# A change to a kernel

A Trainium2 kernel in Tile for eight cores. Each change is traced through the code before it is run; then its result is given, and at the end why.

## The inputs

From the reference program:

~~~python
D_MODEL = 1024
BATCH = 1
SEQ = 1024
DEPTH = 1
D_ATTN = D_MODEL // 2
HEAD_DIM_A = 64
N_HEADS_A = D_ATTN // HEAD_DIM_A
DILATED_BRANCHES = ((128, 1), (512, 4), (2048, 16))
BAND_BLOCK = 128
D_MLSTM = D_MODEL // 2
N_HEADS_M = 4
HEAD_DIM_M = D_MLSTM // N_HEADS_M
CONV_WIDTH = 4
MLSTM_CHUNK = 128
D_MIX = D_ATTN + D_MLSTM
PROJ_WIDTHS = (D_ATTN, D_ATTN, D_ATTN, D_MLSTM, D_MLSTM, D_MLSTM, N_HEADS_M, N_HEADS_M)
N_EXPERTS = 32
TOP_K = 4
D_EXPERT = D_MODEL
SWIGLU_LIMIT = 7.0
SWIGLU_ALPHA = 1.702
MOE_BLOCK = 128
DEEPNORM_ALPHA = (2 * DEPTH) ** 0.25
DEEPNORM_BETA = (8 * DEPTH) ** -0.25
LN_EPS = 1e-5
RMS_EPS = 1e-6
kernel_name = "hymba_dilated_mlstm_moe_deepnorm"
~~~

The reference program's inputs, by name, type and shape, before any split over the cores:

~~~text
x: bfloat16 [1, 1024, 1024]
w_in: bfloat16 [1, 1024, 3080]
conv_w: bfloat16 [1, 4, 512]
conv_b: bfloat16 [1, 512]
w_mq: bfloat16 [1, 4, 128, 128]
w_mk: bfloat16 [1, 4, 128, 128]
b_igate: bfloat16 [1, 4]
b_fgate: bfloat16 [1, 4]
mnorm_g: bfloat16 [1, 512]
w_out: bfloat16 [1, 1024, 1024]
ln1_g: bfloat16 [1, 1024]
ln1_b: bfloat16 [1, 1024]
w_router: bfloat16 [1, 1024, 32]
b_router: bfloat16 [1, 32]
w_gate: bfloat16 [1, 32, 1024, 1024]
b_gate: bfloat16 [1, 32, 1024]
w_up: bfloat16 [1, 32, 1024, 1024]
b_up: bfloat16 [1, 32, 1024]
w_down: bfloat16 [1, 32, 1024, 1024]
b_down: bfloat16 [1, 32, 1024]
ln2_g: bfloat16 [1, 1024]
ln2_b: bfloat16 [1, 1024]
~~~

## The kernel

This version passes the check below. Parts that the changes do not touch are left out, as marked.

~~~python
import numpy as np
import concourse.bass as bass
from concourse import mybir
from concourse.replica_groups import PhysicalAddress, get_dma_mask_from_physical, logical_to_physical_core_id
BF = mybir.dt.bfloat16
F32 = mybir.dt.float32
U32 = mybir.dt.uint32
I32 = mybir.dt.int32
CAP = 256
SYNC = mybir.DependencyInfo(mybir.DependencyClass.Sync, mybir.DependencyReason.SCHED_ONLY)
ALU = mybir.AluOpType
ACT = mybir.ActivationFunctionType
# ... lines 13 to 67 left out
def kernel(tc, ins, outs):
# ... lines 69 to 74 left out
    ypart = [nc.dram_tensor(f"ypart{i}", [1280, 512], BF) for i in range(2)]
# ... lines 76 to 78 left out
    pid = nc.partition_id()
    hd = pid // 2
# ... lines 81 to 83 left out
    with tc.sbuf_pool(name="wpool", bufs=4) as wpool, tc.sbuf_pool(name="keep", bufs=1) as keep, tc.sbuf_pool(name="b16", bufs=2) as b16p:
# ... lines 85 to 88 left out
        def ps(dt=F32, shape=None):
            return psp.tile(shape or [128, 512], dt, name="ps", tag="ps")
# ... lines 91 to 110 left out
        tri_f = cf[:, 128:256]
        ones_f = cf[:, 256:384]
# ... lines 113 to 122 left out
        cols = keep.tile([128, 128], F32, name="cols")
# ... lines 124 to 131 left out
        mx_ = mix.__enter__()
# ... lines 133 to 139 left out
        s2p = s2c.__enter__()
        def b2t(shape, name):
            return b2p.tile(shape, BF, name=name, tag="b2")
# ... lines 143 to 145 left out
        zt = b2t([128, 1024], "zt")
# ... lines 147 to 156 left out
        xT = b16p.tile([128, 8, 1024], BF, name="xT", tag="b16")
        ws = mx_.tile([128, 8, 392], BF, name="ws")
        def wcol(c0, n, o):
            src = w_in[0, :, bass.ds(c0, n)].rearrange("(k p) c -> p k c", p=128)
# ... lines 161 to 171 left out
        for o, nm, k in ((0, "b_gate", 32), (32, "b_up", 32), (64, "b_down", 32), (96, "mnorm_g", 4), (100, "ln1_g", 8), (108, "ln1_b", 8),
                         (116, "conv_w", 4), (120, "conv_b", 1)):
            src = ins[nm][0]
            if len(src.shape) == 2:
                src = src.rearrange("a b -> (a b)")
            nc.scalar.dma_start(out=rows[o:o + k, :], in_=src.rearrange("(k p) -> k p", p=128))
        big = mx_.tile([128, 2], BF, name="big")
# ... lines 179 to 187 left out
        wom = mx_.tile([128, 8, 512], BF, name="wom")
# ... lines 189 to 199 left out
        def proj(o, n, h):
            p = ps()
            for d in range(8):
                nc.tensor.matmul(p[0:n, :], ws[:, d, o:o + n], xT[:, d, 512 * h:512 * h + 512], start=d == 0, stop=d == 7)
            return p
        xm = b2t([128, 1028], "xm")
        nc.vector.memset(xm[:, 0:4], 0.0)
        dg = mx_.tile([128, 4, 128], BF, name="dg")
# ... lines 208 to 218 left out
        qT = b2t([65, 1024], "qT")
        kT = b2t([65, 1024], "kT")
        nc.gpsimd.memset(kT[64:65, :], -1.0)
        nc.gpsimd.memset(qT[64:65, :], 0.0)
        def qkproj(h):
            p = proj(0, 128, h)
            nc.scalar.copy(qT[0:64, 512 * h:512 * h + 512], p[0:64, :])
            nc.vector.tensor_copy(kT[0:64, 512 * h:512 * h + 512], p[64:128, :])
        mxs = mx_.tile([128, 24], BF, name="mxs")
        def s4(tl, r, b0, n):
            return tl[:, bass.ds(r + 512 * b0, n, step=4)]
        def s8(tl, b):
            return tl[:, bass.ds(b, 128, step=8)]
        def score(o, q, k, mask, first):
            nc.tensor.matmul(o, idb, mask, start=first, stop=False, skip_group_check=True)
            nc.tensor.matmul(o, q, k, start=False, stop=True, skip_group_check=True)
        def p1_local(g):
            p = ps(F32, [128, 2, 256])
            for i in range(2):
                b = 2 * g + i
                qb = qT[:, 128 * b:128 * b + 128]
                if b == 0:
                    score(p[:, i, 128:256], qb, kT[:, 0:128], m_cur, True)
                else:
                    score(p[:, i, :], qb, kT[:, 128 * b - 128:128 * b + 128], m_prev_cur, i == 0)
            if g == 0:
                nc.vector.reduce_max(mxs[:, 0:1], p[:, 0, 128:256], axis=AX.X)
                nc.vector.reduce_max(mxs[:, 1:2], p[:, 1, :], axis=AX.X)
            else:
                nc.vector.reduce_max(mxs[:, 2 * g:2 * g + 2], p[:], axis=AX.X)
        def p1_four():
            p = ps(F32, [128, 4, 128])
# ... lines 251 to 253 left out
        def p1_four2(g):
            p = ps(F32, [128, 2, 256])
# ... lines 256 to 259 left out
        def p1_eight(g):
            p = ps(F32, [128, 4, 128])
            for i in range(4):
                b = 4 * g + i
                score(p[:, i, :], s8(qT, b), s8(kT, b), m_blk, i == 0)
            nc.vector.reduce_max(mxs[:, 16 + 4 * g:20 + 4 * g], p[:], axis=AX.X)
        keep_busy(3, xs[:, 3])
        qkproj(0)
# ... lines 268 to 291 stand in the diff
        for tl, nm in ((g1, "ln1_g"), (b1, "ln1_b"), (g2, "ln2_g"), (b2, "ln2_b")):
            nc.sync.dma_start(out=tl[:], in_=ins[nm][0].partition_broadcast(128))
        wts = {}
        def load_w(i, pool, halves=(0, 1)):
            e, nm = i // 3, ("w_gate", "w_up", "w_down")[i % 3]
            if (e, nm) not in wts:
                wts[e, nm] = pool.tile([128, 8, 1024], BF, name="wt", tag="b16" if pool is b16p else "wt")
            return [nc.sync.dma_start(out=wts[e, nm][:, 4 * hf:4 * hf + 4, :],
                                      in_=ins[nm][0, e, 512 * hf:512 * hf + 512, :].rearrange("(k p) c -> p k c", p=128)) for hf in halves]
        for i in range(4):
# ... lines 302 to 323 stand in the diff
            nc.scalar.copy(vT[:, 512 * h:512 * h + 512], p[:])
        va = mx_.tile([128, 3, 8, 128], BF, name="va")
        vm = b2t([128, 8, 128], "vm")
        nc.gpsimd.memset(va[:, :, :, 64:128], 1.0)
        nc.gpsimd.memset(vm[:, :, 64:128], 1.0)
        def vtok():
            p1 = ps(BF, [128, 8, 128])
            for t in range(8):
                nc.tensor.transpose(p1[:, t, :], vT[:, 128 * t:128 * t + 128], idb)
            nc.scalar.copy(va[:, 0, :, 0:64], p1[:, :, 0:64])
            nc.scalar.copy(vm[:, :, 0:64], p1[:, :, 64:128])
            p2 = ps(BF, [128, 2, 8, 64])
            for r in range(4):
                for b in range(2):
                    nc.tensor.transpose(p2[:, 0, 2 * r + b, :], vT[0:64, bass.ds(r + 512 * b, 128, step=4)], idb[0:64, 0:64])
            for b in range(8):
                nc.tensor.transpose(p2[:, 1, b, :], vT[0:64, bass.ds(b, 128, step=8)], idb[0:64, 0:64])
            nc.scalar.copy(va[:, 1:3, :, 0:64], p2[:])
        Bb = mx_.tile([128, 8, 128], F32, name="Bb")
        negm = mx_.tile([64, 8, 128], F32, name="negm")
        Bend = mx_.tile([128, 8], F32, name="Bend")
        wcol_ = mx_.tile([128, 8], F32, name="wcol_")
# ... lines 346 to 354 stand in the diff
            pbb, pGb = bcs[h]
            carry = Bb[:, 3, 127:128] if h else zer[:]
            nc.vector.tensor_tensor_scan(Bb[:, 4 * h:4 * h + 4, :].rearrange("p c t -> p (c t)"), pbb[:].rearrange("p c t -> p (c t)"),
# ... lines 358 to 363 stand in the diff
            for h in range(2):
                Xh = s2p.tile([128, 4, 128], F32, name="X", tag="s2")
                Rh = s2p.tile([128, 4, 128], F32, name="R", tag="s2")
                for c in range(4):
                    nc.vector.scalar_tensor_tensor(Xh[:, c, :], mTf, bj[:, 4 * h + c:4 * h + c + 1], Bb[:, 4 * h + c, :], ALU.add, ALU.subtract)
                c0 = 1 if h == 0 else 0
                nc.gpsimd.tensor_tensor(Rh[:, c0:4, :], Bend[:, 4 * h + c0 - 1:4 * h + 3].unsqueeze(2).to_broadcast([128, 4 - c0, 128]), Bb[:, 4 * h + c0:4 * h + 4, :], ALU.subtract)
                Xs.append(Xh)
# ... lines 372 to 408 stand in the diff
        nc.vector.tensor_tensor(rh3[:], mxs[:, 16:24].unsqueeze(2).to_broadcast([128, 8, 8]), own3.unsqueeze(1).to_broadcast([128, 8, 8]), ALU.mult)
        pmx = ps(F32, [128, 2, 8])
        for r in range(4):
            for b in range(2):
# ... lines 413 to 418 stand in the diff
        nc.vector.tensor_tensor(mtb[:], mt[:], pmx[:, 1, :], ALU.max)
        for h in range(2):
            p = ps()
            for b in range(4):
                nc.tensor.matmul(p[0:1, 128 * b:128 * b + 128], mtb[:, 4 * h + b:4 * h + b + 1], idb, start=b == 0, stop=b == 3, skip_group_check=True)
            (nc.scalar.copy if h else nc.vector.tensor_copy)(qT[64:65, 512 * h:512 * h + 512], p[0:1, :])
        po = [pop.tile([128, 512], F32, name=f"po{h}", tag="po") for h in range(2)]
        opened = [True, True]
        def pv(h, o, vt, pt):
            nc.tensor.matmul(o, vt, pt, start=opened[h], stop=False, skip_group_check=True)
            opened[h] = False
        units = []
        for b in range(8):
            n = 256 if b < 7 else 128
            units.append((kT[:, 128 * b:128 * b + 128], qT[:, 128 * b:128 * b + n], mT_cur_next[:, 0:n], va[:, 0, b, :],
                          [(128 * b + 128 * i, 1) for i in range(n // 128)], n))
        for b in range(8):
            units.append((s8(kT, b), s8(qT, b), mT_blk, va[:, 2, b, :], b, 128))
        for r in range(4):
            for b in range(2):
                n = 256 if b == 0 else 128
                units.append((s4(kT, r, b, 128), s4(qT, r, b, n), mT_cur_next[:, 0:n], va[:, 1, 2 * r + b, :],
# ... lines 441 to 443 left out
        for u in units:
            if tot + u[5] > 512:
                groups.append((cur, tot))
                cur, tot = [], 0
            cur.append((u, tot))
            tot += u[5]
        groups.append((cur, tot))
        def p2_group(cur, tot):
            p = ps()
# ... lines 453 to 455 left out
            nc.scalar.activation(pt[:, 0:tot], p[:, 0:tot], ACT.Exp, scale=0.125)
            for (kk, qq, mm, vt, outsl, n), off in cur:
                if isinstance(outsl, int):
                    for h in range(2):
                        pv(h, po[h][:, bass.ds(outsl, 64, step=8)], vt, pt[:, off + 64 * h:off + 64 * h + 64])
                else:
                    for i, (s0, stp) in enumerate(outsl):
                        pv(s0 // 512, po[s0 // 512][:, bass.ds(s0 % 512, 128, step=stp)], vt, pt[:, off + 128 * i:off + 128 * i + 128])
        qm = b2t([128, 1024], "qm")
        km = b2t([128, 1024], "km")
        kt = b2t([128, 8, 128], "kt")
        def qkm(h):
            hs = slice(512 * h, 512 * h + 512)
            p = ps()
            nc.tensor.matmul(p[:], wmqk[:, 0, :], xcT[:, hs], start=True, stop=True)
            nc.scalar.mul(qm[:, hs], p[:], 128.0 ** -0.5)
            p = ps()
            nc.tensor.matmul(p[:], wmqk[:, 1, :], xcT[:, hs], start=True, stop=True)
            nc.vector.tensor_copy(km[:, hs], p[:])
            p = ps(F32, [128, 4, 128])
# ... lines 476 to 501 stand in the diff
            p = ps(F32, [128, 4, 128])
            for c in range(4 * h, min(7, 4 * h + 4)):
                nc.tensor.matmul(p[:, c % 4, :], kt[:, c, :], vw[:, c, :], start=c % 4 == 0, stop=True, skip_group_check=True)
            for c in range(4 * h, min(7, 4 * h + 4)):
                if c == 0:
                    nc.vector.tensor_copy(C[:, 1, :], p[:, 0, :])
                else:
                    nc.vector.scalar_tensor_tensor(C[:, c + 1, :], C[:, c, :], dcol[:, c:c + 1], p[:, c % 4, :], ALU.mult, ALU.add)
        nc.gpsimd.tensor_copy(Cb[:, 1:8], C[:, 1:8])
        qs = b2t([128, 8, 128], "qs")
        nc.vector.tensor_tensor(qs[:, 1:8], rq[:, 1:8], qm[:].rearrange("p (c t) -> p c t", c=8)[:, 1:8], ALU.mult)
        PT = b2t([128, 8, 128], "PT")
        for h in range(2):
            p = ps(F32, [128, 4, 128])
            for c in range(4 * h, 4 * h + 4):
                nc.tensor.matmul(p[:, c % 4, :], km[:, 128 * c:128 * c + 128], qm[:, 128 * c:128 * c + 128], start=c % 4 == 0, stop=True, skip_group_check=True)
            nc.vector.tensor_tensor(PT[:, 4 * h:4 * h + 4], p[:], E[:, 4 * h:4 * h + 4], ALU.mult)
        gb_wr = mx_.tile([128, 8, 64], F32, name="gb_wr")
        gwr = gb_wr[:, :, 0:32]
        nc.gpsimd.tensor_tensor(gwr, wr[:], g1c.unsqueeze(2).to_broadcast([128, 8, 32]), ALU.mult)
        nc.gpsimd.tensor_tensor(gb_wr[:, :, 32:64], wr[:], b1c.unsqueeze(2).to_broadcast([128, 8, 32]), ALU.mult)
        pgb = ps(F32, [128, 64])
        for d in range(8):
            nc.tensor.matmul(pgb[:], ones_f, gb_wr[:, d, :], start=d == 0, stop=d == 7)
# ... lines 526 to 528 left out
        nc.vector.tensor_tensor(cbr[:], pgb[:, 32:64], brt[:], ALU.add)
        snd = b2t([128, 1024], "snd")
        for h in range(2):
            hs = slice(512 * h, 512 * h + 512)
            p = ps(F32, [128, 4, 128])
            for c in range(4 * h, 4 * h + 4):
                nc.tensor.matmul(p[:, c % 4, :], vm[:, c, :], PT[:, c, :], start=c % 4 == 0, stop=c == 0, skip_group_check=True)
                if c:
                    nc.tensor.matmul(p[:, c % 4, :], Cb[:, c, :], qs[:, c, :], start=False, stop=True, skip_group_check=True)
            pv_ = p[:].rearrange("p c t -> p (c t)")
            dn = s2p.tile([64, 512], F32, name="dn", tag="s2")
            nc.scalar.activation(dn[:], pv_[64:128], ACT.Abs)
            nc.scalar.activation(dn[:], dn[:], ACT.Ln, bias=eps30[:])
            nc.vector.tensor_tensor(dn[:], dn[:], negm[:].rearrange("p c t -> p (c t)")[:, hs], ALU.max)
            nc.scalar.activation(dn[:], dn[:], ACT.Exp, scale=-1.0)
            nc.vector.tensor_tensor(snd[64:128, hs], pv_[0:64], dn[:], ALU.mult)
        for h in range(2):
            hs = slice(512 * h, 512 * h + 512)
            la = s2p.tile([64, 512], F32, name="la", tag="s2")
            nc.scalar.activation(la[:], po[h][64:128, :], ACT.Ln)
            nc.scalar.activation(la[:], la[:], ACT.Exp, scale=-1.0)
            nc.vector.tensor_tensor(snd[0:64, hs], po[h][0:64, :], la[:], ALU.mult)
        dump("snd", snd[:])
        warm = ps()
        for i in range(5):
            nc.tensor.matmul(warm[:], idb, snd[:, 0:512], start=True, stop=True, skip_group_check=True)
        rcv = b2t([128, 8, 128], "rcv")
        with tc.collective(replica_groups=GROUPS, shared_outs=[rcv[:]], sems=1) as cc:
            inc = cc.remote_dma_broadcast_einops(rcv[:], snd[:].rearrange("p (s t) -> p s t", s=8), remote_sem=cc.sems[0],
                                                 rearrange="R p S t -> S p R t")
            cc.wait_inc(cc.sems[0], inc, acquire=[rcv[:]])
        epsr = mx_.tile([128, 1], F32, name="epsr")
        nc.vector.memset(epsr[:], 1e-6)
# ... lines 562 to 568 stand in the diff
            for i in range(2):
                nc.tensor.matmul(pss[:, h, :], ones_o[64:128, :], sq[64:128, 2 * h + i, :], start=(h == 0 and i == 0), stop=i == 1, skip_group_check=True)
        for i in range(5):
            nc.tensor.matmul(warm[:], idb, rcv[:, 0:4, :], start=True, stop=True, skip_group_check=True)
        rs = b2t([128, 4, 128], "rs")
        rsl = s2p.tile([128, 4, 128], F32, name="rsl", tag="s2")
        nc.scalar.activation(rsl[64:128], pss[64:128], ACT.Ln, bias=epsr[64:128])
        nc.scalar.activation(rs[64:128], rsl[64:128], ACT.Exp, scale=-0.5)
# ... lines 577 to 583 stand in the diff
        hT = f4t([128, 8, 128], "hT")
        z = f4t([128, 1024], "z")
        for h in range(2):
            hs = slice(512 * h, 512 * h + 512)
            py = ps()
            for s in range(8):
                nc.tensor.matmul(py[:], rc2[:, s, :], wo[:, s, hs], start=s == 0, stop=s == 7)
            nc.vector.scalar_tensor_tensor(z[:, hs], xo[:, hs], ALPHA, py[:], ALU.mult, ALU.add)
            nc.vector.bn_stats(st1[:, h, :], z[:, hs])
            pt_ = ps(F32, [128, 4, 128])
# ... lines 594 to 600 stand in the diff
        mv1 = mx_.tile([128, 2], F32, name="mv1")
        nc.vector.bn_aggr(mv1[:], st1[:].rearrange("p a b -> p (a b)"))
        rstd1 = mx_.tile([128, 1], F32, name="rstd1")
        nc.scalar.activation(rstd1[:], mv1[:, 1:2], ACT.Ln, bias=epsl[:])
        nc.scalar.activation(rstd1[:], rstd1[:], ACT.Exp, scale=-0.5)
        nmu = mx_.tile([128, 1], F32, name="nmu")
        nc.vector.tensor_scalar(nmu[:], mv1[:, 0:1], -1.0, None, ALU.mult)
        zg1 = hres
        nc.vector.scalar_tensor_tensor(zg1[:], z[:], mv1[:, 0:1], g1[:], ALU.subtract, ALU.mult)
        lg = mx_.tile([128, 32], F32, name="lg")
        nc.vector.scalar_tensor_tensor(lg[:], cg[:], nmu[:], pl[:], ALU.mult, ALU.add)
        nc.vector.scalar_tensor_tensor(lg[:], lg[:], rstd1[:], cbr[:], ALU.mult, ALU.add)
        for h in range(2):
            hs = slice(512 * h, 512 * h + 512)
            nc.vector.scalar_tensor_tensor(hb[:, hs], zg1[:, hs], rstd1[:], b1[:, hs], ALU.mult, ALU.add)
# ... lines 616 to 618 left out
        nc.vector.tensor_scalar(nm[:], v8[:, 0:1], -1.0, None, ALU.mult)
        ex = mx_.tile([128, 32], F32, name="ex")
        last_exp = nc.scalar.activation(ex[:], lg[:], ACT.Exp, bias=nm[:])
        with tc.issue_after(last_exp.ins):
            nc.scalar.preload_act_table_set("sigmoid_and_others")
        gsum = mx_.tile([128, 1], F32, name="gsum")
        nc.vector.scalar_tensor_tensor(gts[:], lg[:], v8[:, 3:4], ex[:], ALU.is_ge, ALU.mult, accum_out=gsum[:])
        nc.vector.reciprocal(gsum[:], gsum[:])
        last_g = nc.vector.tensor_scalar(gts[:], gts[:], gsum[:], None, ALU.mult)
        with tc.issue_after(last_g.ins):
            nc.vector.scalar_tensor_tensor(hres[:], zg1[:], rstd1[:], b1[:], ALU.mult, ALU.add)
# ... lines 630 to 636 left out
        mix.__exit__(None, None, None)
        poc.__exit__(None, None, None)
        psc.__exit__(None, None, None)
        with tc.sbuf_pool(name="w2", bufs=1) as w2, tc.sbuf_pool(name="moe", bufs=1) as mo, tc.sbuf_pool(name="moe2", bufs=2) as mo2, \
                tc.sbuf_pool(name="sp", bufs=3) as sp, \
# ... lines 642 to 649 stand in the diff
                return lambda j, t: wts[e, ("w_gate", "w_up", "w_down")[j]][:, :, 128 * t:128 * t + 128], lambda j, t: bias3[:, 32 * j + 8 * e + t:32 * j + 8 * e + t + 1]
            gw = mo.tile([128, 8, CAP], BF, name="gw")
            uw = mo.tile([128, 8, CAP], BF, name="uw")
            sw = mo.tile([128, 8, CAP], BF, name="sw")
            yw = mo.tile([128, 8, CAP], BF, name="yw")
# ... lines 655 to 658 left out
            xg = [mo.tile([128, 1024], BF, name=f"xg{k}") for k in range(8)]
            G4 = mo.tile([128, 8, 4], F32, name="G4")
            M4 = mo.tile([128, 8, 4], BF, name="M4")
            pos = mo.tile([128, 8, 4], F32, name="pos")
            gat = mo.tile([128, 8], F32, name="gat")
            ix = mo.tile([128, 8], U32, name="ix")
            acol = mo.tile([128, 8], F32, name="acol")
            cnt = mo.tile([1, 8], I32, name="cnt")
            def slots(S, pidx, e, h, k0):
                for r in range(8):
                    nc.tensor.matmul(pidx, S[:, r, 128 * h:128 * h + 128], V[:, r, e, :], start=(r == 0 and h == 0), stop=r == 7,
                                     skip_group_check=True)
            def index(sx, ixo, gto, ac, n=2):
                nc.vector.tensor_tensor(ac, sx[:, 0:n, 4], slot_neg[:, 0:n], ALU.mult)
                nc.vector.tensor_tensor(ac, ac, sx[:, 0:n, 0], ALU.add)
                nc.vector.tensor_tensor(sx[:, 0:n, 4], sx[:, 0:n, 1], slot_hi[:, 0:n], ALU.add)
                nc.vector.tensor_tensor(ixo, ac, sx[:, 0:n, 4], ALU.add)
                nc.vector.tensor_tensor(gto, sx[:, 0:n, 2], sx[:, 0:n, 3], ALU.add)
            with tc.collective(replica_groups=GROUPS, shared_outs=[gall[:], hall[0:1024, :]], sems=3) as cc:
                i0 = cc.remote_dma_broadcast_einops(hall[0:1024, 0:256], hb[:, 0:256], remote_sem=cc.sems[2], repeat="R p c -> S (R p) c")
                i1 = cc.remote_dma_broadcast_einops(gall[:], gts[:], remote_sem=cc.sems[0], repeat="R p c -> S p R c")
                i2 = cc.remote_dma_broadcast_einops(hall[0:1024, 256:1024], hb[:, 256:1024], remote_sem=cc.sems[1], repeat="R p c -> S (R p) c")
                cc.wait_inc(cc.sems[0], i1, acquire=[gall[:]])
                cc.wait_inc(cc.sems[2], i0, acquire=[hall[0:1024, 0:256]])
# ... lines 683 to 689 stand in the diff
            for r in range(7):
                nc.tensor.matmul(pp[:, r + 1:8, :], ones_b, M4[:, r:r + 1, :].to_broadcast([128, 7 - r, 4]), start=False, stop=r == 6, skip_group_check=True)
            pcn = pst.tile([1, 4], F32, name="pcn", tag="pst")
            for r in range(8):
                nc.tensor.matmul(pcn[:], ones_b[:, 0:1], M4[:, r, :], start=r == 0, stop=r == 7)
            nc.vector.scalar_tensor_tensor(pos[:], pp[:], 1.0, M4[:], ALU.add, ALU.mult)
            nc.vector.tensor_copy(V[:, :, :, 2], G4[:])
            nc.vector.tensor_tensor(V[:, :, :, 3], G4[:], V[:, :, :, 2], ALU.subtract)
# ... lines 698 to 707 left out
            def locate(e, sx):
                sl = slice(2 * e, 2 * e + 2)
# ... lines 710 to 712 left out
            def gather(k):
                return nc.gpsimd.indirect_dma_start(out=xg[k][:], out_offset=None, in_=hall[:, :],
                                                    in_offset=bass.IndirectOffsetOnAxis(ap=ix[:, k:k + 1], axis=0))
            def dyn(ap, rr, eng):
                return ap.shape_from_register(rr[eng]) if rr else ap
            def tr(xs_, both=True):
                xgT = mo2.tile([128, 8, CAP], BF, name="xgT")
                evict = []
                for h, xh in enumerate(xs_):
# ... lines 722 to 724 left out
                    evict.append((xgT[:, :, 128 * h:128 * h + 128], p))
                def finish():
                    for o, p in evict:
                        if both:
                            nc.vector.tensor_copy(o[:, 0:4], p[:, 0:4])
                            nc.scalar.copy(o[:, 4:8], p[:, 4:8])
# ... lines 731 to 733 left out
            def gu(W3, bias, t, xgT, W, rr, pre=(), post=()):
                p = psg.tile([128, 2, CAP], F32, name="pg", tag="psg")
# ... lines 736 to 809 left out
            with tc.If(nmax > CAP):
                with tc.For_i(0, 24, 1) as k:
                    left = nc.values_load(rem[:].rearrange("o a b -> o (a b)")[:, bass.ds(k, 1)], min_val=-1024, max_val=1024,
                                          skip_runtime_bounds_check_because="a count of the 1024 tokens less a multiple of 128 up to 896")
                    with tc.If(left > 0):
# ... lines 815 to 822 left out
                        nc.vector.tensor_scalar(pd_[:], pos[:, :, bass.ds(e, 1)].squeeze(2), blk128[:, bass.ds(k % 6 + 2, 1)], None, ALU.subtract)
                        Vd = mo2.tile([128, 8, 5], BF, name="Vd")
                        nc.vector.tensor_copy(Vd[:], V[:, :, bass.ds(e, 1), :].squeeze(2))
# ... lines 826 to 834 left out
                        nc.gpsimd.indirect_dma_start(out=xf[:], out_offset=None, in_=hall[:, :],
                                                     in_offset=bass.IndirectOffsetOnAxis(ap=ixf[:], axis=0))
                        xt, fx = tr([xf])
                        fx()
                        def wcols(nm, t):
                            return ins[nm][0, bass.ds(e, 1), :, bass.ds(128 * t, 128)].rearrange("o (k p) c -> p (o k) c", p=128)
                        n = 128
                        with tc.For_i(0, 8, 1) as t:
                            w = w2.tile([128, 2, 8, 128], BF, name="wf", tag="wt")
                            p = psg.tile([128, 2, CAP], F32, name="pg", tag="psg")
                            for j, nm in enumerate(("w_gate", "w_up")):
                                nc.sync.dma_start(out=w[:, j], in_=wcols(nm, t), allow_slow_non_contiguous=True)
                                for d in range(8):
                                    nc.tensor.matmul(p[:, j, 0:n], w[:, j, d, :], xt[:, d, 0:n], start=(j == 0 and d == 0), stop=d == 7, skip_group_check=True)
                            g, u, sg = gw[:, 0, 0:n], uw[:, 0, 0:n], gw[:, 1, 0:n]
                            nc.vector.tensor_scalar(g, p[:, 0, 0:n], bd_[:, 0, bass.ds(t, 1)], 7.0, ALU.add, ALU.min)
                            nc.scalar.activation(u, p[:, 1, 0:n], ACT.Identity, bias=bd_[:, 1, bass.ds(t, 1)])
                            nc.scalar.activation(sg, g, ACT.Sigmoid, scale=1.702)
                            nc.vector.tensor_scalar(u, u, -6.0, 8.0, ALU.max, ALU.min)
                            nc.vector.tensor_tensor(u, u, g, ALU.mult)
                            nc.vector.tensor_tensor(sw[:, bass.ds(t, 1), 0:n].squeeze(1), sg, u, ALU.mult)
                        with tc.For_i(0, 8, 1) as t:
                            w = w2.tile([128, 8, 128], BF, name="wf", tag="wt")
# ... lines 858 to 861 left out
                            nc.scalar.activation(yw[:, bass.ds(t, 1), 0:n].squeeze(1), p[:, 0:n], ACT.Identity, bias=bd_[:, 2, bass.ds(t, 1)])
                        for c in range(2):
                            fin(0, c, [(0, gatf[:], ixf[:], xf)])
            def early():
                locate(0, sx0)
                for k in range(2):
                    gather(k)
                S, sx = new_S()
                onehot(1, S, 0, 8)
                find(1, S, sx)()
# ... lines 872 to 880 stand in the diff
                    nc.tensor.matmul(warm[:], idb, S[:, 0:2, :], start=True, stop=True, skip_group_check=True)
                S2, sx2 = new_S()
                onehot(2, S2, 0, 8)
                return S2, sx2
# ... lines 885 to 890 left out
            def extent(e):
# ... lines 892 to 897 left out
                regs.append(rr)
# ... lines 899 to 909 left out
            for e in range(4):
# ... lines 911 to 919 left out
                def last():
                    if e < 3:
                        nxt.extend(tr(xg[2 * e + 2:2 * e + 4], both=False))
# ... lines 923 to 935 left out
            with tc.collective(replica_groups=GROUPS, shared_outs=[rsum[0][:], rsum[1][:]], shared_ins=[ypart[0][:, :], ypart[1][:, :]], sems=2) as cc:
                incs = []
                for c in range(2):
# ... lines 939 to 943 left out
                    incs.append(cc.remote_dma_broadcast_einops(rsum[c][:], ypart[c][0:1024, :], remote_sem=cc.sems[c],
                                                               rearrange="R (S p) c -> S p R c"))
                for c in range(2):
                    cc.wait_inc(cc.sems[c], incs[c], acquire=[rsum[c][:]], acquire_for_writing=[ypart[c][:, :]])
# ... lines 948 to 987 left out
            with tc.collective(replica_groups=GROUPS, shared_outs=[oall_[:]], sems=4) as cc:
                for arm in tc.SwitchCoreId([mybir.EngineType.Pool], n=128):
# ... lines 990 to 992 left out
                    for c in range(2 if rank else 0):
                        cs = slice(512 * c, 512 * c + 512)
                        cc.remote_dma(oall_[:, rank, cs], ob[:, cs], remote_sem=cc.sems[2 * (rank // 4) + c], pid=pa.pnc, routing_id=pa.rid, dma_engine_mask=mask)
                    if rank == 0:
                        for k in range(4):
                            n = 0
                            for r in range(max(1, 4 * (k // 2)), 4 * (k // 2) + 4):
                                src = logical_to_physical_core_id(arm.logical + r, arm.node_id_4)
# ... lines 1001 to 1005 left out
~~~

## The check

Each version is built for the chip and then run in the instruction-level simulator with its race detector on. The run must end, and the outputs must be finite and agree with the reference within bounds. A version can fail by a data race, a semaphore race, a deadlock, NaN or inf, wrong values, a read of memory that it has not written, or a refusal by the build. The simulator fills memory that was never written with NaN and refuses most reads of bytes that still belong to an earlier tile. Tile gives a tile its slot at its first write; tiles of one tag take their slots in the order in which the code first writes them, while other ready work may be reordered; a deadlock over slots is found when the kernel is built.

## Change 1, to the kernel above

~~~diff
--- before.py
+++ after.py
@@ -268,24 +268,8 @@
         for t in range(4, 8):
             xpose(t)
         qkproj(1)
-        p1_local(0)
-        p1_local(1)
         for w in range(4):
             nc.vector.tensor_scalar(dg[:, w, :], idb, cols[:, 116 + w:117 + w], None, ALU.mult)
-        for h in range(2):
-            p = proj(256, 128, h)
-            nc.scalar.copy(xm[:, 4 + 512 * h:516 + 512 * h], p[:])
-            p1_local(2 + h)
-        pg = ps(F32, [128, 8, 8])
-        for t in range(8):
-            for d in range(8):
-                nc.tensor.matmul(pg[:, t, :], xT[:, d, 128 * t:128 * t + 128], ws[:, d, 384:392], start=d == 0, stop=d == 7)
-        gi = mx_.tile([128, 8], F32, name="gi")
-        gf = mx_.tile([128, 8], F32, name="gf")
-        bigf = mx_.tile([128, 2], F32, name="bigf")
-        nc.vector.tensor_copy(bigf[:], big[:])
-        nc.vector.tensor_scalar(gi[:], pg[:, :, bass.ds(hd, 1)].squeeze(2), bigf[:, 0:1], None, ALU.add)
-        nc.vector.tensor_scalar(gf[:], pg[:, :, bass.ds(hd + 4, 1)].squeeze(2), bigf[:, 1:2], None, ALU.add)
         wo = b16p.tile([128, 8, 1024], BF, name="wo", tag="b16")
         nc.sync.dma_start(out=wo[0:64], in_=ins["w_out"][0, 0:512, :].rearrange("(s p) c -> p s c", p=64))
         nc.sync.dma_start(out=wo[64:128], in_=ins["w_out"][0, 512:1024, :].rearrange("(s p) c -> p s c", p=64))
@@ -302,22 +286,52 @@
             load_w(i, wpool)
         zer = mx_.tile([128, 1], F32, name="zer")
         nc.gpsimd.memset(zer[:], 0.0)
-        lf = mx_.tile([128, 8], F32, name="lf")
-        t1 = mx_.tile([128, 8], F32, name="t1")
-        nc.vector.scalar_tensor_tensor(t1[:], gf[:], -1.0, gf[:], ALU.mult, ALU.min)
-        nc.scalar.activation(t1[:], t1[:], ACT.Exp)
-        nc.scalar.activation(t1[:], t1[:], ACT.Ln, bias=1.0)
-        nc.vector.scalar_tensor_tensor(lf[:], gf[:], 0.0, t1[:], ALU.min, ALU.subtract)
-        pG = ps(F32, [128, 8])
-        nc.tensor.matmul(pG[:], tri_f, lf[:], start=True, stop=False, skip_group_check=True)
-        lfp = mx_.tile([128, 8], F32, name="lfp")
-        nc.vector.memset(lfp[:, 0:1], 0.0)
-        nc.vector.tensor_tensor_scan(lfp[:, 1:8], lf[:, 0:7], zer[:].to_broadcast([128, 7]), 0.0, ALU.add, ALU.add)
-        nc.tensor.matmul(pG[:], ones_f, lfp[:], start=False, stop=True, skip_group_check=True)
-        G = mx_.tile([128, 8], F32, name="G")
-        nc.vector.tensor_copy(G[:], pG[:])
-        bj = mx_.tile([128, 8], F32, name="bj")
-        nc.vector.tensor_tensor(bj[:], gi[:], G[:], ALU.subtract)
+        def gates():
+            pg = ps(F32, [128, 8, 8])
+            for t in range(8):
+                for d in range(8):
+                    nc.tensor.matmul(pg[:, t, :], xT[:, d, 128 * t:128 * t + 128], ws[:, d, 384:392], start=d == 0, stop=d == 7)
+            gi = mx_.tile([128, 8], F32, name="gi")
+            gf = mx_.tile([128, 8], F32, name="gf")
+            bigf = mx_.tile([128, 2], F32, name="bigf")
+            nc.vector.tensor_copy(bigf[:], big[:])
+            nc.vector.tensor_scalar(gi[:], pg[:, :, bass.ds(hd, 1)].squeeze(2), bigf[:, 0:1], None, ALU.add)
+            nc.vector.tensor_scalar(gf[:], pg[:, :, bass.ds(hd + 4, 1)].squeeze(2), bigf[:, 1:2], None, ALU.add)
+            lf = mx_.tile([128, 8], F32, name="lf")
+            t1 = mx_.tile([128, 8], F32, name="t1")
+            nc.vector.scalar_tensor_tensor(t1[:], gf[:], -1.0, gf[:], ALU.mult, ALU.min)
+            nc.scalar.activation(t1[:], t1[:], ACT.Exp)
+            nc.scalar.activation(t1[:], t1[:], ACT.Ln, bias=1.0)
+            nc.vector.scalar_tensor_tensor(lf[:], gf[:], 0.0, t1[:], ALU.min, ALU.subtract)
+            return lf, gi, zer
+        def gates2(lf, gi, zer):
+            pG = ps(F32, [128, 8])
+            nc.tensor.matmul(pG[:], tri_f, lf[:], start=True, stop=False, skip_group_check=True)
+            lfp = mx_.tile([128, 8], F32, name="lfp")
+            nc.vector.memset(lfp[:, 0:1], 0.0)
+            nc.vector.tensor_tensor_scan(lfp[:, 1:8], lf[:, 0:7], zer[:].to_broadcast([128, 7]), 0.0, ALU.add, ALU.add)
+            nc.tensor.matmul(pG[:], ones_f, lfp[:], start=False, stop=True, skip_group_check=True)
+            G = mx_.tile([128, 8], F32, name="G")
+            nc.vector.tensor_copy(G[:], pG[:])
+            bj = mx_.tile([128, 8], F32, name="bj")
+            nc.vector.tensor_tensor(bj[:], gi[:], G[:], ALU.subtract)
+            return G, bj
+        def xproj(h):
+            p = proj(256, 128, h)
+            nc.scalar.copy(xm[:, 4 + 512 * h:516 + 512 * h], p[:])
+        xcT = b2t([128, 1024], "xcT")
+        cneg = cols[:, 121:122]
+        nc.vector.tensor_scalar(cneg, cols[:, 120:121], -1.0, None, ALU.mult)
+        def conv(h):
+            hs = slice(512 * h, 512 * h + 512)
+            pc = ps()
+            for w in range(4):
+                nc.tensor.matmul(pc[:], dg[:, w, :], xm[:, 1 + w + 512 * h:1 + w + 512 * h + 512], start=w == 0, stop=w == 3)
+            sg = s2p.tile([128, 512], F32, name="sg", tag="s2")
+            nc.scalar.activation(sg[:], pc[:], ACT.Exp, scale=-1.0, bias=cneg)
+            nc.scalar.activation(sg[:], sg[:], ACT.Ln, bias=1.0)
+            nc.scalar.activation(sg[:], sg[:], ACT.Exp, scale=-1.0)
+            nc.vector.scalar_tensor_tensor(xcT[:, hs], pc[:], cols[:, 120:121], sg[:], ALU.add, ALU.mult)
         vT = b2t([128, 1024], "vT")
         def vproj(h):
             p = proj(128, 128, h)
@@ -346,9 +360,11 @@
         dcol = mx_.tile([128, 8], F32, name="dcol")
         Xs, Rs = [], []
         bcs = {}
+        bj_G = []
+        gms = []
         def bc_pe(h):
             bcs[h] = ps(F32, [128, 4, 128]), ps(F32, [128, 4, 128])
-            for src, pp in zip((bj, G), bcs[h]):
+            for src, pp in zip((bj_G[1], bj_G[0]), bcs[h]):
                 for c in range(4):
                     nc.tensor.matmul(pp[:, c, :], src[:, 4 * h + c:4 * h + c + 1].to_broadcast([128, 128]), idf, start=c == 0, stop=c == 3, skip_group_check=True)
         def bc_dve(h):
@@ -358,6 +374,7 @@
                                          carry.to_broadcast([128, 512]), 0.0, ALU.max, ALU.max)
             nc.vector.scalar_tensor_tensor(negm[:, 4 * h:4 * h + 4, :], pGb[0:64], -1.0, Bb[0:64, 4 * h:4 * h + 4, :], ALU.mult, ALU.subtract)
         def bpost():
+            bj = bj_G[1]
             nc.vector.tensor_copy(Bend[:], Bb[:, :, 127])
             nc.vector.tensor_tensor(wcol_[:], bj[:], Bend[:], ALU.subtract)
             nc.vector.tensor_tensor(dcol[:, 1:8], Bend[:, 0:7], Bend[:, 1:8], ALU.subtract)
@@ -372,37 +389,16 @@
                 Rs.append(Rh)
         eps30 = mx_.tile([64, 1], F32, name="eps30")
         nc.vector.memset(eps30[:], 1e-30)
+        for g in range(4):
+            p1_local(g)
         p1_four()
-        xcT = b2t([128, 1024], "xcT")
-        for h in range(2):
-            pc = ps()
-            for w in range(4):
-                nc.tensor.matmul(pc[:], dg[:, w, :], xm[:, 1 + w + 512 * h:1 + w + 512 * h + 512], start=w == 0, stop=w == 3)
-            last_silu = nc.scalar.activation(xcT[:, 512 * h:512 * h + 512], pc[:], ACT.Silu, bias=cols[:, 120:121])
-        with tc.issue_after(last_silu.ins):
-            nc.scalar.preload_act_table_set("natural_log_exp_and_others")
         p1_four2(0)
         vproj(0)
         p1_four2(1)
+        p1_eight(0)
         vproj(1)
-        p1_eight(0)
         p1_eight(1)
-        vtok()
-        xTo = b2t([128, 8, 128], "xTo")
-        nc.gpsimd.tensor_copy(xTo[:], xT[:, :, bass.ds(pid * 128, 128)])
-        pm = ps(F32, [128, 4, 128])
-        for g in range(4):
-            for d in range(8):
-                nc.tensor.matmul(pm[:, g, :], wom[:, d, 128 * g:128 * g + 128], xTo[:, d, :], start=d == 0, stop=d == 7)
-        tho = s2p.tile([128, 4, 128], F32, name="tho", tag="s2")
-        nc.scalar.activation(tho[:], pm[:], ACT.Exp, scale=-1.0)
-        nc.scalar.activation(tho[:], tho[:], ACT.Ln, bias=1.0)
-        nc.scalar.activation(tho[:], tho[:], ACT.Exp, scale=-1.0)
-        gm = b2t([128, 8, 128], "gm")
-        for g in range(4):
-            for i in range(2):
-                nc.gpsimd.tensor_scalar(gm[64:128, 2 * g + i, :], tho[64 * i:64 * i + 64, g, :], cols[64 * i:64 * i + 64, 96 + g:97 + g], None, ALU.mult)
-        bc_pe(0)
+        lf = gates()
         rh2 = mx_.tile([128, 8, 4], BF, name="rh2")
         nc.vector.tensor_tensor(rh2[:], mxs[:, 8:16].unsqueeze(2).to_broadcast([128, 8, 4]), own2.unsqueeze(1).to_broadcast([128, 8, 4]), ALU.mult)
         rh3 = mx_.tile([128, 8, 8], BF, name="rh3")
@@ -413,6 +409,8 @@
                 nc.tensor.matmul(pmx[:, 0, 4 * b:4 * b + 4], perm2[:, r, :], rh2[:, 4 * b + r, :], start=r == 0 and b == 0, stop=r == 3, skip_group_check=True)
         for b in range(8):
             nc.tensor.matmul(pmx[:, 1, :], perm3[:, b, :], rh3[:, b, :], start=False, stop=b == 7, skip_group_check=True)
+        vtok()
+        xproj(0)
         mt = mx_.tile([128, 8], F32, name="mt")
         mtb = mx_.tile([128, 8], BF, name="mtb")
         nc.vector.tensor_tensor(mt[:], mxs[:, 0:8], pmx[:, 0, :], ALU.max)
@@ -476,26 +474,45 @@
             for c in range(4):
                 nc.tensor.matmul(p[:, c, :], xcT[:, 512 * h + 128 * c:512 * h + 128 * c + 128], wmqk[:, 1, :], start=c == 0, stop=True, skip_group_check=True)
             nc.scalar.copy(kt[:, 4 * h:4 * h + 4, :], p[:])
+        def ogate():
+            xTo = b2t([128, 8, 128], "xTo")
+            nc.gpsimd.tensor_copy(xTo[:], xT[:, :, bass.ds(pid * 128, 128)])
+            pm = ps(F32, [128, 4, 128])
+            for g in range(4):
+                for d in range(8):
+                    nc.tensor.matmul(pm[:, g, :], wom[:, d, 128 * g:128 * g + 128], xTo[:, d, :], start=d == 0, stop=d == 7)
+            tho = s2p.tile([128, 4, 128], F32, name="tho", tag="s2")
+            nc.scalar.activation(tho[:], pm[:], ACT.Exp, scale=-1.0)
+            nc.scalar.activation(tho[:], tho[:], ACT.Ln, bias=1.0)
+            nc.scalar.activation(tho[:], tho[:], ACT.Exp, scale=-1.0)
+            gm = b2t([128, 8, 128], "gm")
+            for g in range(4):
+                for i in range(2):
+                    nc.gpsimd.tensor_scalar(gm[64:128, 2 * g + i, :], tho[64 * i:64 * i + 64, g, :], cols[64 * i:64 * i + 64, 96 + g:97 + g], None, ALU.mult)
+            return gm
+        E = b2t([128, 8, 128], "E")
+        rq = b2t([128, 8, 128], "rq")
+        def erq():
+            for h in range(2):
+                c0 = 1 if h == 0 else 0
+                nc.scalar.activation(E[:, 4 * h:4 * h + 4, :], Xs[h][:], ACT.Exp)
+                nc.scalar.activation(rq[:, 4 * h + c0:4 * h + 4, :], Rs[h][:, c0:4, :], ACT.Exp)
+        steps = {
+            0: (lambda: xproj(1), lambda: conv(0)),
+            1: (lambda: conv(1), lambda: bj_G.extend(gates2(*lf)), lambda: bc_pe(0)),
+            2: (lambda: bc_dve(0), lambda: bc_pe(1), lambda: gms.append(ogate())),
+            3: (lambda: qkm(0), lambda: bc_dve(1)),
+            4: (lambda: bpost(), lambda: qkm(1)),
+            5: (lambda: erq(),),
+        }
         for gi_, (cur, tot) in enumerate(groups):
             p2_group(cur, tot)
-            if gi_ == 0:
-                bc_dve(0)
-                bc_pe(1)
-            if gi_ == 1:
-                bc_dve(1)
-                bpost()
-            if gi_ in (2, 3):
-                qkm(gi_ - 2)
+            for f in steps.get(gi_, ()):
+                f()
         nc.scalar.activation(wcol_[:], wcol_[:], ACT.Exp)
         nc.scalar.activation(dcol[:, 1:8], dcol[:, 1:8], ACT.Exp)
         vw = b2t([128, 8, 128], "vw")
         nc.gpsimd.tensor_tensor(vw[:], vm[:], wcol_[:].unsqueeze(2).to_broadcast([128, 8, 128]), ALU.mult)
-        E = b2t([128, 8, 128], "E")
-        rq = b2t([128, 8, 128], "rq")
-        for h in range(2):
-            c0 = 1 if h == 0 else 0
-            nc.scalar.activation(E[:, 4 * h:4 * h + 4, :], Xs[h][:], ACT.Exp)
-            nc.scalar.activation(rq[:, 4 * h + c0:4 * h + 4, :], Rs[h][:, c0:4, :], ACT.Exp)
         C = f4t([128, 8, 128], "C")
         Cb = b2t([128, 8, 128], "Cb")
         for h in range(2):
@@ -562,7 +579,9 @@
         sq = b2t([128, 8, 128], "sq")
         sqi = nc.vector.tensor_tensor(sq[64:128], rcv[64:128], rcv[64:128], ALU.mult)
         hz = nc.sync.dma_start(out=hall[1024:1280, :].rearrange("(t p) c -> p t c", p=128), in_=zt[:].unsqueeze(1).to_broadcast([128, 2, 1024]))
-        for dma in [hz] + load_w(4, b16p):
+        zeros = [nc.sync.dma_start(out=ypart[hh][0:1024, :].rearrange("(t p) c -> p t c", p=128), in_=zt[:, 0:512].unsqueeze(1).to_broadcast([128, 8, 512]))
+                 for hh in range(2)]
+        for dma in [hz] + zeros:
             tc.add_manual_dep(dma.ins, sqi.ins.name, SYNC, reason="the exchange of the features goes first")
         pss = ps(F32, [128, 4, 128])
         for h in range(4):
@@ -577,7 +596,7 @@
         rc2 = b2t([128, 8, 128], "rc2")
         nc.gpsimd.tensor_copy(rc2[0:64], rcv[0:64])
         hm = b2t([128, 8, 128], "hm")
-        nc.vector.tensor_tensor(hm[64:128], rcv[64:128], gm[64:128], ALU.mult)
+        nc.vector.tensor_tensor(hm[64:128], rcv[64:128], gms[0][64:128], ALU.mult)
         nc.vector.tensor_tensor(rc2[64:128].rearrange("p (h i) t -> p h i t", i=2), hm[64:128].rearrange("p (h i) t -> p h i t", i=2),
                                 rs[64:128].unsqueeze(2).to_broadcast([64, 4, 2, 128]), ALU.mult)
         st1 = mx_.tile([128, 2, 6], F32, name="st1")
@@ -594,7 +613,7 @@
             for d in range(4):
                 nc.tensor.transpose(pt_[:, d, :], z[:, 512 * h + 128 * d:512 * h + 128 * d + 128], idf)
             nc.scalar.copy(hT[:, 4 * h:4 * h + 4], pt_[:])
-        load_w(5, b16p, (0,))
+        load_w(4, b16p, (0,))
         pl = ps(F32, [128, 32])
         for d in range(8):
             nc.tensor.matmul(pl[:], hT[:, d, :], gwr[:, d, :], start=d == 0, stop=d == 7)
@@ -642,8 +661,6 @@
                 tc.psum_pool(name="psg", bufs=2) as psg, tc.psum_pool(name="psd", bufs=4) as psd, tc.psum_pool(name="pst", bufs=2) as pst:
             NE = (mybir.EngineType.PE, mybir.EngineType.DVE, mybir.EngineType.Activation)
             bias3 = mo.tile([128, 96], F32, name="bias3")
-            zt2 = mo.tile([128, 512], BF, name="zt2")
-            nc.gpsimd.memset(zt2[:], 0.0)
             nc.scalar.copy(bias3[:], cols[:, 0:96])
             nc.scalar.activation(bias3[:, 32:64], cols[:, 32:64], ACT.Identity, bias=1.0)
             def wb(e):
@@ -683,7 +700,7 @@
                 cc.wait_inc(cc.sems[1], i2, acquire=[hall[0:1024, 256:1024]])
             nc.vector.tensor_copy(G4[:], gall[:, :, bass.ds(pid * 4, 4)])
             m4 = nc.vector.tensor_scalar(M4[:], G4[:], 0.0, None, ALU.is_gt)
-            for dma in load_w(5, b16p, (1,)):
+            for dma in load_w(4, b16p, (1,)):
                 tc.add_manual_dep(dma.ins, m4.ins.name, SYNC, reason="the exchange of h goes first")
             pp = pst.tile([128, 8, 4], F32, name="pp", tag="pst")
             nc.tensor.matmul(pp[:], tri_s, M4[:], start=True, stop=False, skip_group_check=True)
@@ -872,9 +889,7 @@
                 locate(1, sx)
                 for k in range(2, 4):
                     last_gather = gather(k)
-                zeros = [nc.sync.dma_start(out=ypart[hh][0:1024, :].rearrange("(t p) c -> p t c", p=128), in_=zt2[:].unsqueeze(1).to_broadcast([128, 8, 512]))
-                         for hh in range(2)]
-                for dma in load_w(6, w2) + zeros:
+                for dma in load_w(5, b16p) + load_w(6, w2):
                     tc.add_manual_dep(dma.ins, last_gather.ins.name, SYNC, reason="the gathers go first")
                 warm = pst.tile([128, 512], F32, name="warm", tag="pst")
                 for i in range(6):
~~~

### Trace

1. The hunks, in the diff's order.
- Early block: `p1_local`, the x projection and the gate projection leave; `dg` stays.
- Definitions: `gates`, `gates2`, `xproj` and `conv` appear. They touch `ps` banks, `mx_` tiles, `xm`, `xcT` (tag b2), `sg` (tag s2) and column 121 of `cols`.
- `bc_pe` and `bpost` take G and bj from the list `bj_G`.
- Silu and its table preload go; `p1_local` 0..3 run before `p1_four`, and `gates()` follows `p1_eight(1)`.
- `vtok` and `xproj(0)` follow `pmx`.
- `ogate`, `erq` and a `steps` dictionary are spread over the groups.
- `zeros` for `ypart` come from `zt`, and `zt2` goes.
- `gm` becomes `gms[0]`.
- Weights 4 and 5 load later (tag b16).

2. Do all steps run? The units have widths 7x256, 128, then 8x128, then four pairs 256,128. Packed in that order to 512: groups 0, 1, 2 hold two 256s; group 3 holds 256+128+128; group 4 holds 4x128; group 5 holds 3x128=384, because the next 256 would give 640. Groups 6 to 9 hold 384 each. That is ten groups, and keys 0 to 5 all occur. Lines 441-443 are left out; the printed loop supports this count.

3. Names. `lf = gates()` holds `(lf, gi, zer)`, and `gates2(*lf)` matches its three parameters. It returns `G, bj`, so `bj_G[0]` is G and `bj_G[1]` is bj. `zip((bj_G[1], bj_G[0]), bcs[h])` keeps bj in the first bank and G in the second, as `pbb, pGb = bcs[h]` expects. The `extend` stands before `bc_pe(0)` within step 1, so the list is filled in time. `zer` is set by memset above, and `gates` only returns it. The names agree.

4. Gate chain order. Step 1 runs `gates2` and `bc_pe(0)`. Step 2 runs `bc_dve(0)`, then `bc_pe(1)`. Step 3 runs `bc_dve(1)`, whose carry `Bb[:, 3, 127:128]` step 2 wrote. Step 4 runs `bpost`, reading all of `Bb`; step 5 runs `erq` on `Xs` and `Rs`, each with two entries by then. The Exp of `wcol_` and `dcol` comes after the loop. Every producer precedes its reader in program order, so Tile sees the true dependencies.

5. Conv inputs. `conv(0)` with w=3 reads xm columns 4..515, and with w=0 columns 1..512. The memset covers 0..3 and `xproj(0)` covers 4..515. `conv(1)` reads 513..1027, and `xproj(1)` writes 516..1027 in step 0. Step 3, `qkm(0)`, reads xcT columns 0..511 from `conv(0)`; step 4 reads the rest from `conv(1)`. All are written first.

6. Is the new sigmoid right? `cneg` is minus the bias, so Exp gives exp(-(pc+b)). Ln with bias 1.0 gives ln(1+exp(-x)), and Exp at scale -1 gives 1/(1+exp(-x)). The last operation multiplies (pc+b) by it: silu. The first Exp overflows only for x below about -88, which a width-4 convolution of projections should not reach. `scalar_tensor_tensor` has a single PSUM tensor, `pc`, and `sg` is SBUF fp32, so the operands are legal. `pc` keeps its bank until that read.

7. Does column 121 of `cols` hold something? The listed rows end at 120+1, so parameters fill 0..120. `cols` is `[128, 128]` and `bias3` reads only 0:96. The `cneg` write stands after the `dg` reads of `cols`. The lines that fill `cols` are left out; no printed reader uses 121 for anything else.

8. Removed preload: could Exp run under the wrong table? The Trainium skill's page on activation tables says a compiler pass places a load before every activation that needs one. The old code also ran Exp and Ln on t1 before Silu without a printed preload there. Exp and Ln share one named set. No correctness hangs on the removed line.

9. Maxima and row 64. `p1_local` 0..3 write `mxs` columns 0..7, `p1_four` and `p1_four2` come next, then 16..23. `mt` reads 0:8 later. The overwrite of `qT[64:65]` still comes after every p1 score in code order, so all those scores see the zero row. `score` puts the mask first with `start=first`, then accumulates the product onto it, as before.

10. PSUM. `pmx` is open across `vtok` (two banks) and `xproj(0)` (one); its reader needs only `mxs` and `pmx`, so it drains without those. `bc_pe(0)` holds two `ps` slots until `bc_dve(0)`, with only group 2's bank between. `bc_pe(1)` holds two while `pm`, group 3's bank and `qkm(0)`'s banks pass through one at a time. The older order also had two held banks beside `pmx` and other `ps` tiles. None of the passing tiles needs a held pair released first, unless the pool were very small; its size is left out.

11. Tag s2: sg(0), sg(1), tho, then X0, R0, X1, R1. The sg and tho tiles die inside their own function. The old code kept all four X and R through several groups, so at least four slots are likely; now they end in step 5. Pressure falls.

12. Tag b2: at step 5 the live tiles are zt, qT, kT, vm, gm, qm, km, kt, E, rq, which is ten. xcT died with `qkm(1)`. The old peak was nine: zt, qT, kT, vm, xcT, gm, qm, km, kt, and again nine at rq. With nine slots, rq would wait for the last groups to free qT or kT. Those groups need no new b2 tile unless `pt` carries that tag, in which case a cycle would close. The pool depth and the line for `pt` are left out, so this stays an open risk without a proven failure.

13. xT and wo hold them before weight 4. `load_w(4, b16p, (0,))` takes xT's slot, whose last readers are `ogate` and `gates`, both earlier. The other half writes the same tile through `wts`. `load_w(5, b16p)` takes wo's slot after the `py` matmuls. Each key has both halves loaded, and the order 4 then 5 holds. Waiting on `last_gather` makes no cycle, as the gathers need neither weight.

14. `zeros` read `zt[:, 0:512]`, zeroed and kept alive by `hz` already; eight broadcast copies match `[128, 8, 512]` in BF. They write `ypart` rows 0..1023 earlier than before, ahead of any printed expert output, and Tile still sees the DRAM dependency. Removing `zt2` leaves no printed reader.

15. `gms[0]` is filled in step 2 and read after the exchange. `xTo` still reads live xT. `E` and `rq` column ranges are unchanged, and `rq[:, 0]` is still unread.

16. Weighing: no certain fault on the printed lines. The riskiest new access is E and rq claiming b2 slots while qT and kT live; only an unseen depth and tag could turn it into a deadlock. The riskiest new data read is `conv` on `xm`, closed by `xproj(0)` and `xproj(1)` preceding `conv(0)` and `conv(1)`. The forecast is a pass, with a slot deadlock the main alternative.

Verdict before the run: it passes the check (chance of passing: 77 in 100).

### Result

The version passed the check.

## Why change 1 passed

A near version deadlocked:

~~~text
concourse.bass_interp.DeadlockException: Deadlock detected!
Tile tho_868 (needed by I-869, InstActivation from kernel.py::484) is waiting for a slot of tag 's2' of pool 's2' (bufs=4); all of that tag's slots are held by R_753, R_760, X_752, X_759.
Tile wt_1851 (needed by I-1852, InstDMACopy from kernel.py::283) is waiting for a slot of tag 'wt' (without tag= or offset=, a tile's tag is its name) of pool 'wpool' (bufs=4); all of that tag's slots are held by wt_334, wt_337, wt_340, wt_343.
If the tiles on a line above must be live at the same time, raise bufs= for their tag or give some of them another tag.
[cut]
~~~

From that version to this one (the hunks that bear on the fault; 7 others are left out):

~~~diff
--- before.py
+++ after.py
@@ -490,10 +491,18 @@
                     nc.gpsimd.tensor_scalar(gm[64:128, 2 * g + i, :], tho[64 * i:64 * i + 64, g, :], cols[64 * i:64 * i + 64, 96 + g:97 + g], None, ALU.mult)
             return gm
+        E = b2t([128, 8, 128], "E")
+        rq = b2t([128, 8, 128], "rq")
+        def erq():
+            for h in range(2):
+                c0 = 1 if h == 0 else 0
+                nc.scalar.activation(E[:, 4 * h:4 * h + 4, :], Xs[h][:], ACT.Exp)
+                nc.scalar.activation(rq[:, 4 * h + c0:4 * h + 4, :], Rs[h][:, c0:4, :], ACT.Exp)
         steps = {
             0: (lambda: xproj(1), lambda: conv(0)),
             1: (lambda: conv(1), lambda: bj_G.extend(gates2(*lf)), lambda: bc_pe(0)),
-            2: (lambda: bc_dve(0), lambda: bc_pe(1)),
+            2: (lambda: bc_dve(0), lambda: bc_pe(1), lambda: gms.append(ogate())),
             3: (lambda: qkm(0), lambda: bc_dve(1)),
             4: (lambda: bpost(), lambda: qkm(1)),
+            5: (lambda: erq(),),
         }
         for gi_, (cur, tot) in enumerate(groups):
@@ -501,15 +510,8 @@
             for f in steps.get(gi_, ()):
                 f()
-        gm = ogate()
         nc.scalar.activation(wcol_[:], wcol_[:], ACT.Exp)
         nc.scalar.activation(dcol[:, 1:8], dcol[:, 1:8], ACT.Exp)
         vw = b2t([128, 8, 128], "vw")
         nc.gpsimd.tensor_tensor(vw[:], vm[:], wcol_[:].unsqueeze(2).to_broadcast([128, 8, 128]), ALU.mult)
-        E = b2t([128, 8, 128], "E")
-        rq = b2t([128, 8, 128], "rq")
-        for h in range(2):
-            c0 = 1 if h == 0 else 0
-            nc.scalar.activation(E[:, 4 * h:4 * h + 4, :], Xs[h][:], ACT.Exp)
-            nc.scalar.activation(rq[:, 4 * h + c0:4 * h + 4, :], Rs[h][:, c0:4, :], ACT.Exp)
         C = f4t([128, 8, 128], "C")
         Cb = b2t([128, 8, 128], "Cb")
~~~

The easiest place to break was tag `s2`, which the message gives four slots. `bpost()` fills all four with X0, R0, X1, R1, and only the Exp activations in `erq()` free them. No other printed s2 tile that those Exps have to wait for may be first written between these two. In the passing version `sg` comes in steps 0 and 1 and `tho` in step 2 (`gms.append(ogate())`). Then come `bpost()` in step 4 and `erq()` in step 5; `dn` is later.

The near version ran `gm = ogate()` after the loop, behind `bpost()` and ahead of the Exps. Its message says it: `tho_868` waits, slots held by `R_753, R_760, X_752, X_759`. The likely reason that reordering could not help is tag b2. There `gm` is first written before `E`, and tiles of one tag keep code order. So `E` waits for `gm`, `gm` for `tho`, `tho` for an X or R slot, and those for `E`'s and `rq`'s Exps. The message does not print this second half. The `wt_1851` line is likely work stuck behind it, as `wt_334` to `wt_343` are the four preloaded weights. The kernel before the change was safe because `tho` preceded `bpost()`. The rule comes from the stated slot behaviour of Tile and the message.

On a chip. No chip run of this version is shown, and a pass in the simulator leaves that open.

The trace in hindsight. Step 11 decided it: `sg`, `sg`, `tho`, then X and R, with at least four slots; the message confirms four. It never said that `tho` between `bpost()` and `erq()` would be fatal, and step 16 ranked the b2 slots higher.

Step 13 is false in "whose last readers are `ogate` and `gates`": `xproj(0)` and `xproj(1)` read xT after `gates()`; `ogate` is the last. The conclusion stands.

Recounted: ten groups, and ten live b2 tiles against nine before. The pass settles step 12's doubt about a b2 deadlock and step 10's about the PSUM pool, though both depths are unprinted. Steps 2, 7, 10 and 12 rested on left-out lines.

To carry over. When a helper that takes a slot of a shared tag is moved, check that it does not fall between the writes that fill every slot of that tag and the reads that free them. Also check whether those reads first write a tile of another tag that queues behind the helper's own output.
